# A change to a kernel

A Trainium2 kernel in raw Bass. Each change is traced through the code before it is run; then its result is given, and at the end why.

## The inputs

From the reference program:

~~~python
D_MODEL = 1024
BATCH = 1
SEQ = 1024
DEPTH = 2
CTX_LEN = 256
GRID_W = 64
HGRN_HEADS = 8
HGRN_HEAD_DIM = D_MODEL // HGRN_HEADS
CHUNK = 64
CONV_WIDTH = 3
FFN_HIDDEN = ((8 * D_MODEL + 3 * 256 - 1) // (3 * 256)) * 256
N_HGRN_LAYERS = (DEPTH + 1) // 2
N_CONV_LAYERS = DEPTH // 2
N_MOD = 6
EPS = 1e-6
F_FLOOR = 1e-6
kernel_name = "hybrid_hgrn2_shortconv_dit_trunk"
_drawn_inputs = setup_inputs
def setup_inputs(seed: int = 0) -> dict:
    key = jax.random.key(seed)
    ks = jax.random.split(key, 16)
    d = D_MODEL
    def nrm(k, shape, scale):
        return scale * jax.random.normal(k, shape, jnp.float32)
    return {
        "x": nrm(ks[0], (BATCH, SEQ, d), 1.0),
        "c": nrm(ks[1], (BATCH, d), 1.0),
        "ctx": nrm(ks[2], (BATCH, CTX_LEN, d), 1.0),
        "c_ctx": nrm(ks[3], (d,), 1.0),
        "ada_w": nrm(ks[4], (DEPTH, d, N_MOD * d), 0.5 * d ** -0.5),
        "ada_b": nrm(ks[5], (DEPTH, N_MOD * d), 0.01),
        "norm_w": 1.0 + nrm(ks[6], (DEPTH, 4, d), 0.05),
        "hgrn_w_in": nrm(ks[7], (N_HGRN_LAYERS, d, 5 * d), d ** -0.5),
        "hgrn_w_out": nrm(ks[8], (N_HGRN_LAYERS, d, d), d ** -0.5),
        "hgrn_gnorm": 1.0 + nrm(ks[9], (N_HGRN_LAYERS, HGRN_HEAD_DIM), 0.05),
        "hgrn_lb": 1.0 + nrm(ks[10], (N_HGRN_LAYERS, HGRN_HEADS * HGRN_HEAD_DIM), 0.5),
        "conv_w_in": nrm(ks[11], (N_CONV_LAYERS, d, 3 * d), d ** -0.5),
        "conv_w": nrm(ks[12], (N_CONV_LAYERS, CONV_WIDTH, d), CONV_WIDTH ** -0.5),
        "conv_w_out": nrm(ks[13], (N_CONV_LAYERS, d, d), d ** -0.5),
        "ffn_w_in": nrm(ks[14], (DEPTH, d, 2 * FFN_HIDDEN), d ** -0.5),
        "ffn_w_out": nrm(ks[15], (DEPTH, FFN_HIDDEN, d), FFN_HIDDEN ** -0.5),
    }
def setup_inputs(seed=0):
    import zlib
    import numpy as np
    out = dict(_drawn_inputs(seed))
    spreads = {}
    factors = {'ctx': 37.297, 'c_ctx': 26.881, 'hgrn_gnorm': 8.731}
    for name, (base, spread) in spreads.items():
        noise = np.random.default_rng([zlib.crc32(name.encode()), seed]).standard_normal(out[name].shape)
        drawn = base * np.exp(spread * noise) if base else spread * noise
        out[name] = __import__('jax').numpy.asarray(drawn.astype(out[name].dtype))
    for name, factor in factors.items():
        out[name] = (out[name] * factor).astype(out[name].dtype)
    return out
~~~

## The kernel

This version passes the check below. Parts that the changes do not touch are left out, as marked.

~~~python
from contextlib import ExitStack
import concourse.bass as bass
from concourse import mybir
F32 = mybir.dt.float32
F32R = mybir.dt.float32r
U8 = mybir.dt.uint8
ACT = mybir.ActivationFunctionType
ALU = mybir.AluOpType
P = 128
D = 1024
KB = D // P
SEQ, CTX = 1024, 256
# ... lines 13 to 18 left out
LAT = SEQ // P
# ... lines 20 to 59 left out
IN_TIME = (M2, M4, M5, M3, M1, M7), (M2, M4, M5, M3)
# ... lines 61 to 163 left out
def build_trunk(nc, x, ctx, cond, ada, ada_bias, norm_w, lb_raw, gnorm, conv_w,
# ... lines 165 to 286 left out
    with ctx_mgr:
# ... lines 288 to 750 left out
        def _(pe):
# ... lines 752 to 776 left out
            def turn_block(inst, block, half):
                n = block_turns(inst, block)[half]
                pe.wait_ge(S["diag_done"], D0[inst] + normed(inst).index(block) + 1)
                pe.wait_ge(S["modulated"], modulated_after(turn_before(n)))
                b = turn_bank(n)
                for i, kb in enumerate(turn_rows(half)):
                    mm = pe.matmul(bank(b, i * P, (i + 1) * P), chunk(stream(inst, block), kb),
                                   diag_of(inst, block), start=True, stop=True)
                mm.then_inc(S["turned"], 1)
# ... lines 786 to 901 left out
                                   start=True, stop=True)
                mm.then_inc(S["scan_full"], 1)
            def level(hh, i, part):
                b = scan_use(hh, U_LEVEL + 2 * i + part)
                pe.wait_ge(S["k_merged"], hh * 4 * LEVELS + 2 * (2 * i + part) + 2)
                for d in (FWD, BWD):
                    pe.wait_ge(scan_sem[d], hh * SCAN_STEPS + (1 if i == 0 else 5 * (i - 1) + 3 + 2 * part))
                for c in range(4 * part, 4 * part + 4):
                    mm = pe.matmul(bank(b, (c % 4) * P, (c % 4 + 1) * P), chunk(k_both, c),
                                   both(q_all, c * P, 1 << i), start=True, stop=True)
                mm.then_inc(S["scan_full"], 1)
            def key_transposes(hh, d, part):
                if part == 0:
                    pe.wait_ge(scan_sem[d], hh * SCAN_STEPS + SCAN_STEPS)
                transposes(hh, (U_KF, U_KB)[d] + part, k[d], state_chunks(d)[4 * part:4 * part + 4])
            def key_values(hh, d, part):
                pe.wait_ge(S["scan_evac"], hh * ACT_EVACS + (ACT_EVACS + 3 + 3 * d + part + 1))
                b = scan_use(hh, (U_KVF, U_KVB)[d] + part)
                for j, c in enumerate(state_chunks(d)[4 * part:4 * part + 4]):
                    mm = pe.matmul(bank(b, j * P, (j + 1) * P), k_tok[:, 4 * part + j, :], v_tok[:, c, :],
                                   start=True, stop=True)
                mm.then_inc(S["scan_full"], 1)
            def outputs(hh, part):
                pe.wait_ge(S["scores_evac"], hh * SCORE_EVACS + 2 * SCORE_EVACS)
                pe.wait_ge(S["last_scores"], hh * 4 + (credit["last_scores"] + 4))
                for d in (FWD, BWD):
                    pe.wait_ge(state_sem[d], hh * STATE_OPS + 2 * STATE_OPS)
                b = scan_use(hh, U_O + part)
                for c in range(4 * part, 4 * part + 4):
                    dst = bank(b, (c % 4) * P, (c % 4 + 1) * P)
                    pe.matmul(dst, v_tok[:, CCH + c, :], scores[:, c, :], start=True, stop=False)
                    pe.matmul(dst, state[FWD][:, c, :], chunk(qd[FWD], c), start=False, stop=False)
                    mm = pe.matmul(dst, state[BWD][:, c, :], chunk(qd[BWD], c), start=False, stop=True)
                mm.then_inc(S["scan_full"], 1)
            def output_sums(hh, part):
                pe.wait_ge(S["o_squared"], hh * 2 + (credit["o_squared"] + part + 1))
                b = scan_use(hh, U_BC + part)
                pe.matmul(bank(b), ones[:, 0:1].broadcast_to([P, P]), o_sq[:, cols_of(part)], start=True, stop=True
                          ).then_inc(S["scan_full"], 1)
            def rows_products(f, dst, place, c, kb, tb, first, last):
                hi, lo = place
                tokens, cols = slice(tb % 4 * P, (tb % 4 + 1) * P), cols_of(c)
                of_hi, of_lo = (part[tb // 4][:, kb, tokens] for part in mix_halves[f])
                begin = pe.matmul(dst, of_hi, hi[:, cols], start=first, stop=False)
                pe.matmul(dst, of_hi, lo[:, cols], start=False, stop=False)
                return begin, pe.matmul(dst, of_lo, hi[:, cols], start=False, stop=last)
            def projection_rows(f, kb, n0, places):
                panel_begin(n0 + kb)
                for tb in range(2):
                    for c in range(2):
                        begin, mm = rows_products(f, bank(2 * tb + c), places[kb], c, kb, tb, kb == 0, kb == KB - 1)
                        if tb == c == 0:
                            begin.then_inc(S["panel_started"], 1)
                        if kb == KB - 1 and c == 1:
                            mm.then_inc(S["proj_full"], 1)
                        yield
            def projection_blocks(sub, inst, places):
                f = sub // 2
                pe.wait_ge(S["row_ready"], sub + 1)
                for tb in range(2, LAT):
                    pe.wait_ge(S["proj_evac"], LAT * (sub // 2) + tb - 1)
                    if f == 0:
                        for half in range(2):
                            turn_block(inst, tb - 2, half)
                        for c in range(2):
                            dst = bank(2 * (tb % 2) + c)
                            pe.matmul(as_blocks(dst), ident[:, :], part_of(tb, c), start=True, stop=False)
                            _, mm = rows_products(f, dst, places[KB - 1], c, KB - 1, tb, False, True)
                        mm.then_inc(S["proj_full"], 1)
                        continue
                    for kb in range(KB):
# ... lines 973 to 983 stand in the diff
                    panel_begin(N_HGRN_OUT + kb)
                    pe.wait_ge(S["mix_split"], early(0, kb) + 1)
                    for tb in (2, 3):
                        for c in range(2):
                            begin, mm = rows_products(0, bank(2 * (tb % 2) + c), hgrn_rows[kb], c, kb, tb,
                                                      kb == 0, kb == KB - 2)
                            if tb == 2 and c == 0:
                                begin.then_inc(S["panel_started"], 1)
                            if kb == KB - 2:
                                mm.then_inc(S["part_full"], 1)
                            yield
                out_rows(0, 6)
                for i, (tb, c) in enumerate(PARTS[4:] + [(0, 0), (0, 1), (1, 0), (1, 1)]):
                    pe.wait_ge(S["part_evac"], i + 1)
                    if tb >= 4:
                        pe.wait_ge(S["mix_split"], early(1, KB - 2) + 1)
                    for kb in range(KB - 1):
                        _, mm = rows_products(0, bank(2 * (tb % 2) + c), hgrn_rows[kb], c, kb, tb, kb == 0,
                                              tb >= 4 and kb == KB - 2)
                        if kb == KB - 2:
                            mm.then_inc(S["part_full" if tb >= 4 else "fill_done"], 1)
                        yield
            def head(gemm_of, parity, scan_of, first=False):
                hg, hs = gemm_of, scan_of
                def context_block(i, ci):
                    pe.wait_ge(S["ctx_evac"], hg * 3 + (ci + 1))
                    for kb in range(KB):
                        _, mm = products(ctx_out, ring[(parity + i) % 2], kb, hc_hi[:, kb, :], hc_lo[:, kb, :],
                                         kb == 0, kb == KB - 1)
                    mm.then_inc(S["ctx_full"], 1)
                def first_pair():
                    for slot in range(2):
                        panel_begin(N_HEADS + slot)
                    for half in range(2):
                        for kb in range(KB):
                            pe.wait_ge(S["h_ready"], 12 * half + 2 * (kb // 2) + 2)
                            for slot in range(2):
                                begin, mm = products(bank(2 * half + slot), ring[slot], kb, h_hi[:, kb, cols_of(half)],
                                                     h_lo[:, kb, cols_of(half)], kb == 0, kb == KB - 1)
                                if (half, kb, slot) in ((0, 0, 0), (1, KB - 1, 1)):
                                    begin.then_inc(S["panel_started"], 1)
                                if kb == KB - 1:
                                    mm.then_inc(S["gemm_full"], 1)
                            if half == 0 and kb < 7:
                                turn(0, 5 + kb)
                            elif half == 1 and kb < 2:
                                turn(0, 18 + kb)
                        if half == 0:
                            for t in range(12, 15):
                                turn(0, t)
                            pe.wait_ge(S["h_ready"], 12)
                            context_block(0, 0)
                            turn(0, 15)
                            turn(0, 16)
                            context_block(1, 1)
                            turn(0, 17)
                def steps():
                    if hg is None:
                        yield from fill()
                        return
                    for i in range(HEAD_PANELS):
                        if first and i < 2:
                            if i == 0:
                                first_pair()
                            continue
                        n, o = hg * HEAD_PANELS + (N_HEADS + i), hg * 10 + (O_HEADS + 2 * i)
                        yield from gemm_blocks(n, o, ring[(parity + i) % 2], (parity + i) % 2, normed_half)
                        if i in (0, 1, 3):
                            context_block(i, {0: 0, 1: 1, 3: 2}[i])
                    ada_sums(hg)
                it = steps()
# ... lines 1055 to 1134 left out
            def ffn(f):
# ... lines 1136 to 1168 left out
                def product(k, slot, kind, b, first=False, turns_at=()):
                    pe.wait_ge(S["unit_ready"], k + (k0 + 1))
                    of_hi, of_lo = xs[f][kind][:2]
                    for kb in range(4):
# ... lines 1173 to 1179 left out
                        if kb in turns_at:
                            turn_block(2 * f + 1, LAT - 1, turns_at.index(kb))
# ... lines 1182 to 1287 left out
        def _(act):
# ... lines 1289 to 1322 left out
            def turned_raw(inst, block):
                for half in range(2):
                    n = block_turns(inst, block)[half]
                    src = bank(turn_bank(n))
                    act.wait_ge(S["turned"], n + 1)
                    for i, kb in enumerate(turn_rows(half)):
                        c = inst * KB + kb
                        copy(raw_b[inst // 2][:, kb, block * P:(block + 1) * P], src[:, i * P:(i + 1) * P],
                             "modulated", ACT.Identity, scale=in_scale[:, c:c + 1],
                             bias=mods[:, 3 * KB * inst + kb:3 * KB * inst + kb + 1])
# ... lines 1333 to 1338 left out
            def x_highs(f, block, kinds=None):
                for kind, b in X_PARTS[f]:
                    if b == block and (kinds is None or kind in kinds):
                        x_high(f, kind, b)
# ... lines 1343 to 1527 left out
                    evacuate(2, 0, cols(q, 0), scale=head_scale[:, 0:1])
                    panel_high(3)
                merge_level(5)
                if hs is not None:
                    merge_keys(6, 0)
                if hg is not None:
                    evacuate(2, 1, cols(q, 1), scale=head_scale[:, 0:1])
                if hs is not None:
                    merge_keys(6, 1)
                if hs is not None:
                    b = 1 << LAST
                    for part in range(2):
                        src = bank(scan_bank(U_LEVEL + 2 * LAST + part)).rearrange("p (c t) -> p c t", t=P)
                        for d in (FWD, BWD):
                            rows, cs = slice(K_HALF[d] * b, K_HALF[d] * b + b), slice(Q_HALF[d] * b, Q_HALF[d] * b + b)
                            copy(scores[rows, 4 * part:4 * part + 4, cs], src[rows, :, cs], "last_scores")
                    if hg is None:
                        out_row_copy(0)
                        for i in (4, 5):
                            part_out(i)
                    for part in range(3):
                        key_tokens(FWD, part)
                    if hg is None:
                        part_out(6)
                    for part in range(3):
                        key_tokens(BWD, part)
                    if hg is None:
                        for i in (7, 8, 9):
                            part_out(i)
                if hg is not None:
                    if hs is not None:
                        act.wait_ge(S["scan_full"], hs * SCAN_USES + (SCAN_USES + U_V + 3))
                    evacuate(3, 0, cols(v_t, 0, CTX))
                    panel_high(4)
                    evacuate(3, 1, cols(v_t, 1, CTX))
                    evacuate_ctx(2, v_t[:, 0:CTX])
                if hs is not None:
                    for part in range(2):
                        b = scan_bank(U_O + part)
                        copy(cols(o_sq, part), bank(b), "o_squared", ACT.Square)
                    for part in range(2):
                        b = scan_bank(U_BC + part)
                        act.activation(cols(o_sq, part), bank(b), ACT.Sqrt, bias=eps[:, 0:1], scale=1.0 / P
                                       ).then_inc(S["ostd_ready"], 1)
                if hg is None:
                    for i in (10, 11):
                        part_out(i)
                if hg is not None:
                    if isinstance(hg, int) and hg == HEADS - 1:
                        for r in range(4):
                            row_high(r)
                    if hs is not None:
                        act.wait_ge(S["gs_ready"], hs + 1)
                    evacuate(4, 0, cols(g, 0))
                    if not last:
                        panel_high(5)
                    evacuate(4, 1, cols(g, 1))
            head(0, None, 0)
            with act.Fori(0, HEADS // 2 - 1) as i:
                head(i * 2 + 1, i * 2, 1)
                head(i * 2 + 2, i * 2 + 1, 0)
            head(HEADS - 1, HEADS - 2, 1, last=True)
            head(None, HEADS - 1, 0)
            for half in range(2):
                act.wait_ge(S["mix_ready"], credit["mix_ready"] + 2 * (KB - 1) + half + 1)
                copy(mix_halves[0][0][half][:, KB - 1, :], last_mix[:, half, :], "mix_hi")
            def projection(sub, inst):
                f = sub // 2
                if f == 1:
                    out_row_copy(sub)
                act.wait_ge(S["mods_ready"], 2 * inst)
# ... lines 1599 to 1610 stand in the diff
            def ffn(f):
                k0, sub = FFN_UNITS * f, 2 * f
                inst = sub + 1
                def c_of(u):
                    return c_sets[1 if isinstance(u, int) and u == 1 else 0]
                def copy_m2(u, b):
                    act.wait_ge(S["product_full"], product_at(f, u, M2) + 1)
                    if not isinstance(u, int) or u > 1:
                        act.wait_ge(S["hidden_ready"], u * 2 + (2 * PAIRS * f - 1))
                    copy(c_of(u)[:, 2, :], bank(b), "c_copied")
                    if not isinstance(u, int) or u > 1:
                        act.wait_ge(S["hidden_ready"], u * 2 + 2 * PAIRS * f)
                    copy(c_of(u)[:, 3, :], bank(b), "c_copied", scale=-1.0)
                def copy_m4(u, b):
                    act.wait_ge(S["product_full"], product_at(f, u, M4) + 1)
                    copy(c_of(u)[:, 0, :], bank(b), "c_copied")
                def copy_m3(u, b):
                    act.wait_ge(S["product_full"], product_at(f, u, M3) + 1)
                    copy(c_of(u)[:, 1, :], bank(b), "c_copied")
# ... lines 1630 to 1638 stand in the diff
                x_highs(f, LAT - 1, (M5, M3))
                first_high(f, 5)
                copy_m2(1, 2)
                copy_m4(1, 3)
                first_high(f, 6)
                if f == 0:
                    x_highs(f, LAT - 1, (M1, M7))
                    first_high(f, 7)
                else:
                    for kind in (M1, M7):
                        for b in LATE:
                            x_high(f, kind, b)
                        if kind == M1:
                            first_high(f, 7)
                copy_m3(0, 0)
                first_high(f, 8)
                gate_out(0, 1)
                first_high(f, 9)
                first_high(f, 10)
                gate_out(0, 0)
                first_high(f, 11)
                first_high(f, 12)
                copy_m3(1, 1)
                first_high(f, 13)
                gate_out(1, 1)
                def group_high(u, k, slot, l, loads):
                    nth, kind = l // PRODUCTS, l % PRODUCTS
                    unit = units[(slot + l) % 4]
                    freed = k + (k0 + freed_of(l - 4))
                    if nth < 2 and kind in SUMMED:
                        unit_high(f, k, unit, kind, *RAW_SLOTS[nth], summed_after(f, u + nth, kind), None)
                    elif nth < 2:
                        up, gate = RAW_SLOTS[nth]
                        at_raw = up if kind == M4 else gate
                        count = loads + 16 * ((2, 3)[nth])
                        unit_high(f, k, unit, kind, up, gate, freed, (at_raw, count))
                    else:
                        out_high(unit, l - 2 * PRODUCTS, (2, 0), freed, (loads + 48, loads + 64))
                def out_high(unit, part, slots, freed, counts):
                    act.wait_ge(S["unit_started"], freed)
                    act.wait_ge(S[f"raw_loaded{slots[part // 2]}"], counts[part // 2] + 16 * (FFN_RAWS // 3) * f)
                    copy(unit[0][:, :], out_part(part, slots), "unit_hi")
                def next_highs(u, k, slot, loads):
                    group_high(u, k, slot, 0, loads)
                    group_high(u, k, slot, 1, loads)
                def group(u, k, slot, b, loads, last=False):
                    for l in range(2 * PRODUCTS):
                        nth, kind = l // PRODUCTS, l % PRODUCTS
                        if kind == 1:
                            copy_m2(u + nth, (b + l - 1) % 4)
                        elif kind == 2:
                            copy_m4(u + nth, (b + l - 1) % 4)
                        elif kind == 3:
                            copy_m3(u + nth, (b + l - 1) % 4)
                        group_high(u, k, slot, l + 2, loads)
                        if kind == 4:
                            gate_out(u + nth, 1)
                        elif kind == 6:
                            gate_out(u + nth, 0)
                    for l in (16, 17):
                        group_high(u, k, slot, l, loads)
                    if not last:
                        next_highs(u + 2, k + GROUP_UNITS, (slot + 2) % 4, loads + 32)
                next_highs(2, 2 * PRODUCTS, 2, 0)
                gate_out(1, 0)
                group(2, 2 * PRODUCTS, 2, 2, 0)
                with act.Fori(0, (FFN_GROUPS - 3) // 2) as i:
                    for e in range(2):
                        group(i * 4 + (4 + 2 * e), i * (2 * GROUP_UNITS) + (2 * PRODUCTS + GROUP_UNITS * (1 + e)),
                              2 * e, 2 * e, i * 64 + (32 + 32 * e))
                k = FFN_UNITS - GROUP_UNITS - 4
# ... lines 1710 to 1767 left out
        @block.vector
        def _(dve):
            V = nc.vector
            def tt(dst, a, b, op, sem):
                V.tensor_tensor(dst, a, b, op).then_inc(S[sem], 1)
            for name in ("scores_evac", "state_f", "state_b", "o_gated", "mix_ready"):
                dve.sem_inc(S[name], credit[name])
            dve.sem_inc(S["partial_evac"], 4)
            dve.sem_inc(S["conv_done"], 5)
            dve.wait_ge(S["small_loaded"], 16 * 6)
            dve.wait_ge(S["params"], 1)
            one_layer = lb_exp[:, 0:KB]
            e = lb_exp[:, KB:2 * KB]
            inv = lb_exp[:, 2 * KB:3 * KB]
            tt(e, lbr[:, :], one_layer, ALU.subtract, "params")
            dve.wait_ge(S["params"], 3)
            V.reciprocal(inv, e).then_inc(S["params"], 1)
            dve.wait_ge(S["params"], 4)
            tt(e, e, inv, ALU.mult, "params")
            dve.wait_ge(S["params"], 5)
            tt(lb[:, :], e, e, ALU.subtract, "params")
            dve.wait_ge(S["params"], 6)
            V.tensor_scalar(one_minus_lb[:, :], lb[:, :], -1.0, 1.0, ALU.mult, ALU.add).then_inc(S["params"], 1)
            dve.wait_ge(S["params"], 7)
            V.tensor_scalar(q_scale[:, :], one_minus_lb[:, :], float(P) ** -0.5, None, ALU.mult
                            ).then_inc(S["params"], 1)
            def x_norm(inst, block):
                n = D0[inst] + normed(inst).index(block)
                c = slice(block, block + 1)
                dve.wait_ge(S["x_std_done"], n + 1)
                V.reciprocal(x_rstd[:, c], x_std[:, c]).then_inc(S["x_rstd_done"], 1)
                dve.wait_ge(S["x_rstd_done"], n + 1)
                i = normed(inst).index(block)
                ring_of = 6 if inst == 0 else 4
                if i >= ring_of:
                    dve.wait_ge(S["turned"], turned_after(inst, normed(inst)[i - ring_of]))
                elif inst > 0:
                    dve.wait_ge(S["turned"], T0[inst])
                V.tensor_scalar(diag_of(inst, block), ident[:, :], x_rstd[:, c], None, ALU.mult
                                ).then_inc(S["diag_done"], 1)
            def low(inst, t):
                dve.wait_ge(S["h_hi_done"], H0[inst] + t + 1)
                tt(turned_to(1, inst, t), modulated_of(inst, t).rearrange("p (k t) -> p k t", t=QUARTER),
                   turned_to(0, inst, t), ALU.subtract, "h_ready")
            def x_sums(f, block, kinds):
                for kind, b in X_SUMS[f]:
                    if b == block and kind in kinds:
                        dve.wait_ge(S["modulated"], raw_after(f, b))
                        one, other, op = x_terms(f, kind, b)
                        tt(x_part(f, kind, b, 2), one, other, op, "x_summed")
            def x_lows(f, block, kinds):
                for kind, b in X_PARTS[f]:
                    if b == block and kind in kinds:
                        dve.wait_ge(S["x_hi"], x_part_after(f, kind, b))
                        tt(x_part(f, kind, b, 1), x_source(f, kind, b), x_part(f, kind, b, 0),
                           ALU.subtract, "x_ready")
            def y_scale(sub, tb):
                n = LAT * sub + tb
                dve.wait_ge(S["y_std_done"], n + 1)
                V.reciprocal(y_rstd[:, tb:tb + 1], y_std[:, tb:tb + 1]).then_inc(S["y_rstd_done"], 1)
                dve.wait_ge(S["y_rstd_done"], n + 1)
                return y_rstd[:, tb:tb + 1]
            def projection(sub, inst):
                f = sub // 2
                p = LAT * f
                dve.wait_ge(S["row_ready"], sub + 1)
                for tb in range(LAT):
                    slot = xt_slots[f][tb % 4]
                    dve.wait_ge(S[f"x_loaded{tb % 4}"], (16, 64)[f] + 16 * (tb // 4 + 1))
                    V.scalar_tensor_tensor(proj_scaled[f][:, :], psum[:, 2 * (tb % 2) * HALF:2 * (tb % 2 + 1) * HALF],
                                           y_scale(sub, tb), out_row[:, :], ALU.mult, ALU.mult
# ... lines 1839 to 1849 stand in the diff
                for kb in range(KB):
                    src = ada_first[:, ADA_GROUP * 2 * i + kb // 2, (kb % 2) * HALF:(kb % 2 + 1) * HALF]
                    for cond_of in range(2):
                        acc = start_acc[:, i, cond_of, :]
                        weight = silu_cond[:, 2 * kb + cond_of:2 * kb + cond_of + 1]
                        if kb == 0:
                            V.tensor_scalar(acc, src, weight, None, ALU.mult).then_inc(S["start_step"], 1)
                        else:
                            dve.wait_ge(S["start_step"], 16 * i + 2 * kb + cond_of - 1)
                            V.scalar_tensor_tensor(acc, src, weight, acc, ALU.mult, ALU.add
                                                   ).then_inc(S["start_step"], 1)
            dve.wait_ge(S["consts"], 5)
            for tb in range(4):
                x_norm(0, tb)
            dve.wait_ge(S["ada_first_done"], 1)
            sums = ada_first_out.rearrange("p (m two) -> p two m", two=2)
            tt(mods[:, 0:2 * KB], sums[:, 0, :], bias[:, 0:2 * KB], ALU.add, "cmod_done")
            tt(cmods[:, :], sums[:, 1, :], bias[:, 0:2 * KB], ALU.add, "cmod_done")
            dve.wait_ge(S["cmod_done"], 2)
            def weigh(dst, scale, weights, sem):
                V.scalar_tensor_tensor(dst, scale, 1.0, weights, ALU.add, ALU.mult).then_inc(S[sem], 1)
            weigh(in_scale[:, 0:KB], mods[:, KB:2 * KB], nw[:, 0:KB], "cmod_done")
            weigh(in_scale[:, 4 * KB:5 * KB], cmods[:, KB:2 * KB], nw[:, 0:KB], "cmod_done")
            dve.wait_ge(S["cmod_done"], 4)
            def modulate(t):
                q, f = turns(0)[t]
                dve.wait_ge(S["turned"], t + 1)
                for kk in range(2):
                    kb = 2 * f + kk
                    c = (4 * KB if q == CTX_Q else 0) + kb
                    cols = slice(kk * QUARTER, (kk + 1) * QUARTER)
                    V.tensor_scalar(modulated_of(0, t)[:, cols], bank(turn_bank(t))[:, cols],
                                    in_scale[:, c:c + 1], (cmods if q == CTX_Q else mods)[:, kb:kb + 1],
                                    ALU.mult, ALU.add).then_inc(S["modulated_v"], 1)
            x_norm(0, LAT)
            x_norm(0, LAT + 1)
            for t in range(20):
                if t % 2 == 1:
                    modulate(t)
                if t == 11:
                    for tb in range(4, LAT):
                        x_norm(0, tb)
                if t > 0:
                    low(0, t - 1)
            low(0, 19)
            dve.wait_ge(S["masks_f32"], 1 + 4 * LEVELS)
            V.tensor_copy(masks[:, :, :], mask_f32[:, :, :]).then_inc(S["gates_done"], 1)
            def ada_rows(g, a, stage=0):
                if stage != 1:
                    dve.wait_ge(S[f"ada_loaded{a % 2}"], g * 32 + (16 * (a // 2 + 1) - 64 * stage))
                for t in range(2):
                    kb = 2 * a + t
                    if stage == 1:
                        dve.wait_ge(S[f"ada_half{t}"], g * 64 + (16 * (a + 1) - 64 * G_FFN))
                        src = ada_half[t][:, :]
                    else:
                        src = ada_raws[stage // 2][:, a % 2, t * HALF:(t + 1) * HALF]
                    weight = silu_cond[:, 2 * kb:2 * kb + 1]
                    if kb == 0:
                        dve.wait_ge(S["ada_summed"], g + 1)
                        V.tensor_scalar(ada_acc[:, :], src, weight, None, ALU.mult).then_inc(S["ada_step"], 1)
                    else:
                        dve.wait_ge(S["ada_step"], g * 8 + kb)
                        V.scalar_tensor_tensor(ada_acc[:, :], src, weight, ada_acc[:, :],
                                               ALU.mult, ALU.add).then_inc(S["ada_step"], 1)
            def ada_bias_add(g):
                dve.wait_ge(S["ada_summed"], g + 2)
                cols = bass.ds(g * ADA_GROUP + ADA_START, ADA_GROUP)
                tt(mods[:, cols], ada_out, bias[:, cols], ALU.add, "ada_evac")
            def head(gemm_of, scan_of):
                hg, hs = gemm_of, scan_of
# ... lines 1921 to 2011 left out
                    if hg is not None:
                        for a in range(2, ADA_GROUP):
                            ada_rows(hg, a)
                    dve.wait_ge(S["gs_ready"], hs + 1)
                    for part in range(2):
                        use = scan_bank(U_O + part)
                        half = halves_of[part]
                        dve.wait_ge(S["o_squared"], hs * 2 + (credit["o_squared"] + part + 1))
                        tt(half, bank(use).unsqueeze(1), half, ALU.mult, "o_gated")
                    for part in range(2):
                        half = halves_of[part]
                        dve.wait_ge(S["ostd_ready"], hs * 2 + (credit["ostd_ready"] + part + 1))
                        rstd = o_sq[:, part * HALF:(part + 1) * HALF]
                        V.reciprocal(rstd, rstd).then_inc(S["orstd_ready"], 1)
                        dve.wait_ge(S["orstd_ready"], hs * 2 + part + 1)
                        tt(half, half, rstd.unsqueeze(1), ALU.mult, "mix_ready")
                elif hg is not None:
                    scale_of_head()
                    for a in range(ADA_GROUP):
                        ada_rows(hg, a)
                if hg is not None:
                    ada_bias_add(hg)
            head(0, None)
            with dve.Fori(0, HEADS // 2 - 1) as i:
                head(i * 2 + 1, i * 2)
                head(i * 2 + 2, i * 2 + 1)
            head(HEADS - 1, HEADS - 2)
            dve.wait_ge(S["ada_evac"], HEADS)
            tt(out_scale[:, 0:KB], mods[:, 2 * KB:3 * KB], nw[:, KB:2 * KB], ALU.mult, "mods_ready")
            weigh(in_scale[:, KB:2 * KB], mods[:, 4 * KB:5 * KB], nw[:, 2 * KB:3 * KB], "mods_ready")
            tt(out_scale[:, KB:2 * KB], mods[:, 5 * KB:6 * KB], nw[:, 3 * KB:4 * KB], ALU.mult, "mods_ready")
            head(None, HEADS - 1)
            def ffn(f):
                p0 = PARTIALS * f
                y, xt = ys[f], xt_end[f]
                def c_of(u):
                    return c_sets[1 if isinstance(u, int) and u == 1 else 0]
                def add(u, a, b):
                    kind, dst, copied = ((M4, 2, (M4, 0)), (M3, 3, (M3, 0)), (M5, 1, (M3, 0)), (M5, 0, (M4, 0)),
                                         (M1, 0, None), (M1, 3, None), (M7, 0, None), (M6, 3, None))[a - 1]
                    if copied is not None:
                        dve.wait_ge(S["c_copied"], copied_after(f, u, *copied))
                    else:
                        dve.wait_ge(S["c_added"], added_after(f, u, (4, 2, 5, 6)[a - 5]))
                    dve.wait_ge(S["product_full"], product_at(f, u, kind) + 1)
                    c = c_of(u)[:, dst, :]
                    tt(c, c, bank(b), ALU.subtract if a == 4 else ALU.add, "c_added")
                def hidden_part(u, block, half):
                    cols = cols_of(half)
                    done = u * 2 + (2 * PAIRS * f + half + 1)
                    up, gate = c_of(u)[:, 2 + half, :], c_of(u)[:, half, :]
                    hi, lo = hidden_of(block)
                    dve.wait_ge(S["c_added"], added_after(f, u, (1, 8)[half]))
                    dve.wait_ge(S["gate_ready"], u * 2 + (2 * PAIRS * f + 2 - half))
                    tt(up, up, gate, ALU.mult, "hidden_done")
                    dve.wait_ge(S["hidden_done"], done)
                    V.tensor_copy(hi[:, cols], up).then_inc(S["hidden_hi_done"], 1)
                    dve.wait_ge(S["hidden_hi_done"], done)
                    tt(lo[:, cols], up, hi[:, cols], ALU.subtract, "hidden_ready")
                def pair(u, block, b):
                    for a, l in ((1, 1), (2, 2), (3, 3), (4, 3), (5, 4), (6, 4), (7, 5)):
                        add(u, a, (b + l) % 4)
                    hidden_part(u, block, 0)
                    add(u, 8, (b + 6) % 4)
                    hidden_part(u, block, 1)
                def add_partials(grp, first=False):
                    dve.wait_ge(S["partial_evac"], grp * 16 + (p0 + 4))
                    for idx in range(16):
                        dst = y[:, idx % LAT, cols_of(idx // LAT)]
                        dve.wait_ge(S["partial_full"], grp * 16 + (p0 + idx + 1))
                        if first:
# ... lines 2083 to 2090 stand in the diff
                if f == 0:
                    x_sums(f, LAT - 1, (M1, M7))
                    add(1, 1, 3)
                    x_lows(f, LAT - 1, (M1, M7))
                else:
                    for kind in (M1, M7):
                        for b in LATE:
                            x_sums(f, b, (kind,))
                        if kind == M1:
                            add(1, 1, 3)
                        for b in LATE:
                            x_lows(f, b, (kind,))
                for a, n in ((2, 4), (3, 5), (4, 5), (5, 6), (6, 6), (7, 7)):
                    add(0, a, n % 4)
                for slot in range(4):
                    dve.wait_ge(S[f"kept{slot}"], 64 * f + 32)
                hidden_part(0, 0, 0)
                add(0, 8, 0)
                hidden_part(0, 0, 1)
                for a, n in ((2, 9), (3, 10), (4, 10), (5, 11), (6, 11), (7, 12)):
                    add(1, a, n % 4)
                hidden_part(1, 1, 0)
                add(1, 8, 1)
                hidden_part(1, 1, 1)
                for nth in range(2):
                    pair(2 + nth, 2 + nth, (2 + PRODUCTS * nth) % 4)
                add_partials(0, True)
                with dve.Fori(0, (FFN_GROUPS - 3) // 2) as i:
                    for e in range(2):
                        u, b = i * 4 + (4 + 2 * e), 2 * e
                        if f == 0 and e == 0:
                            ada_rows(i + G_FFN, 0, 1)
                        pair(u, 2 * e, b)
                        if f == 0:
                            ada_rows(i + G_FFN, (1, 3)[e], 1)
                        pair(u + 1, 2 * e + 1, (b + PRODUCTS) % 4)
                        if f == 0 and e == 1:
                            ada_bias_add(i + G_FFN)
                        add_partials(i * 2 + (1 + e))
                        if f == 0 and e == 0:
                            ada_rows(i + G_FFN, 2, 1)
                for nth in range(2):
                    pair(PAIRS - 2 + nth, nth, PRODUCTS * nth % 4)
                if f == 0:
                    dve.wait_ge(S["ada_evac"], G_CONV)
                    weigh(in_scale[:, 2 * KB:3 * KB], mods[:, 7 * KB:8 * KB], nw[:, 4 * KB:5 * KB], "mods_ready")
                sub = 2 * f + 1
                first = PARTIALS - 16 + p0
                def add_last(tb, c):
                    u = 2 * tb + c
                    dst = y[:, tb, cols_of(c)]
                    dve.wait_ge(S["partial_full"], first + u + 1)
                    dve.wait_ge(S["partial_evac"], first + u + 4)
                    tt(dst, dst, bank(u % 4), ALU.add, "partial_evac")
                dve.wait_ge(S["row_ready"], sub + 1)
                for tb in range(LAT):
                    if tb % 2 == 0:
                        dve.wait_ge(S[f"x_loaded{tb // 2}"], (64, 112)[f])
                    add_last(tb, 0)
                    if f == 0 and tb in (4, 6):
                        for t in range(2 * tb - 8, 2 * tb - 4):
                            low(2, t)
                    if f == 0 and tb > 0:
                        x_norm(2, tb - 1)
                    add_last(tb, 1)
                    V.scalar_tensor_tensor(y[:, tb, :], y[:, tb, :], y_scale(sub, tb), out_row[:, :],
                                           ALU.mult, ALU.mult).then_inc(S["y_scaled"], 1)
                    dve.wait_ge(S["y_scaled"], LAT * f + tb + 1)
                    tt(xt[:, tb, :], xt[:, tb, :], y[:, tb, :], ALU.add, "x_updated")
                if f == 0:
                    for t in range(8, 12):
# ... lines 2162 to 2219 left out
        kb, m = w.shape[0] // P, w.shape[1] // parts // P
# ... lines 2221 to 2249 left out
~~~

## The check

Each version is built for the chip and then run in the instruction-level simulator with its race detector on. The run must end, and the outputs must be finite and agree with the reference within bounds. A version can fail by a data race, a semaphore race, a deadlock, NaN or inf, wrong values, a read of memory that it has not written, or a refusal by the build. The simulator fills memory that was never written with NaN and refuses most reads of bytes that still belong to an earlier tile.

## Change 1, to the kernel above

~~~diff
--- before.py
+++ after.py
@@ -973,11 +973,14 @@
                         for c in range(2):
                             _, mm = rows_products(f, bank(2 * (tb % 2) + c), places[kb], c, kb, tb,
                                                   kb == 0, kb == KB - 1)
-                        if kb in (0, 1):
-                            turn_block(inst, tb - 2, kb)
+                        if tb == 2 and kb < 2:
+                            turn_block(inst, 0, kb)
+                        if kb in (5, 6):
+                            turn_block(inst, tb - 1, kb - 5)
                     mm.then_inc(S["proj_full"], 1)
-                for half in range(2):
-                    turn_block(inst, LAT - 2, half)
+                if f == 0:
+                    for half in range(2):
+                        turn_block(inst, LAT - 2, half)
             def fill():
                 pe.wait_ge(S["gemm_evac"], 4 + O_CONV)
                 for kb in range(KB - 1):
@@ -1599,12 +1602,12 @@
                 for tb in range(LAT):
                     act.wait_ge(S["proj_full"], LAT * f + tb + 1)
                     y_norm(sub, tb, psum[:, 2 * (tb % 2) * HALF:2 * (tb % 2 + 1) * HALF], junk_proj[f])
-                    if tb >= 2:
-                        turned_raw(inst, tb - 2)
+                    if tb > 0:
+                        turned_raw(inst, tb - 1)
                     act.wait_ge(S["x_updated"], LAT * sub + tb + 1)
                     x_norm(inst, tb, junk_proj[f])
-                    if tb >= 2:
-                        x_highs(f, tb - 2, IN_TIME[f])
+                    if tb > 0:
+                        x_highs(f, tb - 1, IN_TIME[f])
                     if tb in (4, 6):
                         for k in (tb - 4, tb - 3):
                             first_high(f, k)
@@ -1630,9 +1633,7 @@
                 def gate_out(u, half):
                     act.wait_ge(S["c_added"], added_after(f, u, (7, 3)[half]))
                     copy(c_of(u)[:, half, :], c_of(u)[:, half, :], "gate_ready", ACT.Silu)
-                turned_raw(inst, LAT - 2)
                 first_high(f, 4)
-                x_highs(f, LAT - 2, IN_TIME[f])
                 copy_m2(0, 0)
                 turned_raw(inst, LAT - 1)
                 copy_m4(0, 1)
@@ -1839,11 +1840,11 @@
                                            ).then_inc(S["proj_evac"], 1)
                     dve.wait_ge(S["proj_evac"], p + tb + 1)
                     tt(slot[:, :], slot[:, :], proj_scaled[f][:, :], ALU.add, "x_updated")
-                    if tb >= 2:
-                        x_sums(f, tb - 2, IN_TIME[f])
+                    if tb > 0:
+                        x_sums(f, tb - 1, IN_TIME[f])
                     x_norm(inst, tb)
-                    if tb >= 2:
-                        x_lows(f, tb - 2, IN_TIME[f])
+                    if tb > 0:
+                        x_lows(f, tb - 1, IN_TIME[f])
             dve.wait_ge(S["silu_done"], 1)
             for i in range(2):
                 dve.wait_ge(S[f"ada_first{2 * i}"], 16)
@@ -2083,8 +2084,6 @@
                             V.tensor_copy(dst, bank(4 + idx % 4)).then_inc(S["partial_evac"], 1)
                         else:
                             tt(dst, dst, bank(4 + idx % 4), ALU.add, "partial_evac")
-                x_sums(f, LAT - 2, IN_TIME[f])
-                x_lows(f, LAT - 2, IN_TIME[f])
                 add(0, 1, 1)
                 x_sums(f, LAT - 1, (M3,))
                 x_lows(f, LAT - 1, (M5, M3))
~~~

### Trace

1. Hunks in order.
- PE `projection_blocks`, f=1 path: turns of block 0 stay at tb=2, kb 0 and 1; turns of block tb-1 go at kb 5 and 6. It touches `turn_bank(n)`, `diag_done`, `modulated`, `turned`.
- PE tail: the turn of block 6 stays after the loop only for f=0.
- ACT `projection`, both f: `turned_raw` and `x_highs` go from tb-2 (tb>=2) to tb-1 (tb>0). It touches `raw_b`, x parts, `modulated`, `x_hi`.
- ACT `ffn` head: `turned_raw(inst, 6)` and `x_highs(f, 6)` are removed.
- DVE `projection`: `x_sums`/`x_lows` shift to tb-1 (`x_summed`, `x_ready`).
- DVE `ffn` head: the block 6 calls are removed.

2. PE, f=1 coverage. The loop is tb=2..7. At tb=2: kb 0,1 turn block 0 halves 0,1; kb 5,6 turn block 1 halves 0,1. At tb=3: block 2. At tb=5: block 4. At tb=7: block 6. The tail is skipped, and `turn_block(2 * f + 1, LAT - 1, ...)` in `ffn` does block 7. Each block 0..7 is turned once, halves in order, so `turned` climbs as n+1 expects.

3. PE, f=0 coverage. The branch `if f == 0` turns tb-2 at the top and continues, giving 0..5, and the tail gives 6. The new lines inside the kb loop are never reached for f=0. The f=0 schedule on PE is therefore unchanged while ACT and DVE are shifted. Does ACT then wait for a turn that PE issues only after something ACT has yet to do?

4. f=0, first trips. ACT at tb=1 waits `proj_full >= 2`, does `y_norm`, then `turned_raw(inst, 0)` waits for both halves of block 0. PE reaches that turn at tb=2 after `proj_evac >= 1`, `diag_done` of block 0 and `modulated_after(turn_before(n))`. `proj_evac` 1 comes from DVE tb=0, which needs `y_std_done` from ACT tb=0. `diag_done` of block 0 comes from DVE `x_norm(inst, 0)`, needing only ACT's tb=0 `x_norm`. Nothing comes from ACT past tb=1's turned_raw, so the chain closes.

5. f=0, middle trip. ACT tb=4 needs block 3 turned. PE turns it at the top of tb=5 after `proj_evac >= 4`, that is DVE blocks 0..3, and after DVE's `x_norm(inst, 3)` in trip 3. DVE trip 3 first needs `x_sums` of block 2, whose `modulated` comes from ACT trip 3, an earlier trip. Bank reuse needs evacuation of an earlier turn, done by ACT in trips up to 3 in the same block order. No cycle.

6. f=0, last trip. ACT tb=7 waits `proj_full >= 8`, then block 6. PE does the tail turn directly after that `proj_full`, with `diag_done` of 6 from DVE trip 6. DVE trip 7 evacuates after `y_std_done`, which ACT gives before `turned_raw`; then `x_sums(f, 6)` waits for `modulated` from ACT. Finite chain.

7. f=1, first trips. Thresholds are `proj_evac >= 8 + tb - 1`. ACT tb=1 needs block 0 turned, done by PE in tb=2 at kb 0,1 after `proj_evac >= 9`. PE at tb=2, kb=5 then needs `diag_done` of block 1. DVE trip 1 gives it after `x_sums(f, 0)` (needs ACT's `turned_raw(inst, 0)`, now possible) and after ACT `x_norm(inst, 1)`. ACT does that right after `x_updated` from DVE. PE needs no `proj_full 11` consumer for this. Chain closes.

8. f=1, tb=4 and tb=7. PE at kb 5 needs `diag_done` of block 3 (or 6), made in DVE trip 3 (or 6). That trip needs ACT's `turned_raw` of block 2 (or 5), whose turn PE issued in its own tb=3 (or 6) before that trip's `proj_full`. ACT trip 7 finds block 6 turned already before `proj_full` 16. No engine waits on a later trip of itself.

9. ACT against DVE inside one trip tb. ACT: y_norm, turned_raw(tb-1), wait x_updated, x_norm, x_highs(tb-1). DVE: evacuate, x_updated, x_sums(tb-1), x_norm, x_lows(tb-1). `x_sums` waits ACT's turned_raw, before which ACT needs nothing of x_sums. DVE's `x_norm` waits `x_std_done`, issued before ACT's x_highs, which may wait `x_summed`, already issued. `x_lows` waits `x_hi` last. All consistent.

10. Do counted waits still name the right increments? Blocks still go 0..6 with `IN_TIME[f]`, then block 7 and late kinds. Removing the ffn calls leaves order 0..6, 7 on `modulated`, `x_hi`, `x_summed`, `x_ready`. At f=0, tb=7 the parts of block 6 precede `first_high(f, 4)` instead of following it; the counter that first_high bumps is left out, but x parts use `x_hi` through `x_part_after`, and their mutual order stands.

11. Diag ring. `x_norm` of block i>=4 waits `turned_after` block i-4. DVE trip 4 needs block 0 turned, long done. PE reads `diag_of` for block tb-1 while DVE writes that of tb, a different slot of four. The x slot of block tb-1 is reloaded only for block tb+3; its DMA wait is left out, yet turns come no later than before, so reads end no later relative to it.

12. PSUM. Product banks are `2 * (tb % 2) + c`, 0..3. A turn between kb steps uses `start=True`; the Trainium skill's PSUM page says that clears written-bits only in the output's own bank and quadrants. Would block tb-1's bank be one of the open accumulation banks? `turn_bank` is left out. The passing code interleaves turns of blocks 0..5 at kb 0 and 1 with product banks of either parity open in alternate trips, and only block 6 newly lies inside a group. Reuse is gated by `modulated_after(turn_before(n))` with unchanged n order, a completion count from ACT. The printed lines show no overlap.

13. Buffer timing. `raw_b` and x parts of block tb-1 are now written after `proj_full` tb+1, when PE may read mix tokens of block tb+1. Block 6 lands before the loop ends, next to `junk_proj[f]` and `proj_scaled[f]`. Their addresses are left out. The kinds delayed for f=1 (M1, M7 over `LATE`) remain delayed, while the four in time were already written while mix was being read. Block 6 against junk or scaled space is the undecided point; no printed line shows sharing.

14. Data order of the new accesses: the PE read of block tb-1's stream follows `diag_done`, behind ACT's `x_std_done`, behind `x_updated`. ACT's read of the bank follows `turned >= n + 1`. Every operand is the same kind as before on the same engine.

15. Forecast: no cycle, miscount or unordered access follows from the printed lines. The riskiest new access is ACT's `turned_raw(inst, 6)` in trip 7, closed by `act.wait_ge(S["turned"], n + 1)` and PE's tail turn or the kb 5,6 turn. The remaining doubt is hidden aliasing of block 6's space. The version is expected to pass.

Verdict before the run: it passes the check (chance of passing: 76 in 100).

### Result

The version passed the check. It also gave the right result on a Trainium2 chip.

## Why change 1 passed

A near version deadlocked:

~~~text
DeadlockException: Deadlock detected!
simulate(): machine quiescent with 24 timeline(s) still parked — deadlock:
  core 0 I-1150: parked on SemWait { wait: SyncWait { sync_type: semaphore, id: 142, ant_name: Some("turned"), wait_mode: sem_ge_imm, wait_value: Some(54), wait_reg: None }, receive_overhead_ns: 0 }
  core 0 I-13084: parked on SemWait { wait: SyncWait { sync_type: semaphore, id: 142, ant_name: Some("turned"), wait_mode: sem_ge_imm, wait_value: Some(53), wait_reg: None }, receive_overhead_ns: 8 }
[cut]
~~~

From that version to this one:

~~~diff
--- before.py
+++ after.py
@@ -974,4 +974,6 @@
                             _, mm = rows_products(f, bank(2 * (tb % 2) + c), places[kb], c, kb, tb,
                                                   kb == 0, kb == KB - 1)
+                        if tb == 2 and kb < 2:
+                            turn_block(inst, 0, kb)
                         if kb in (5, 6):
                             turn_block(inst, tb - 1, kb - 5)
~~~

The riskiest place is block 0 of the f == 1 path. With the shift, `turn_block(inst, tb - 1, kb - 5)` first runs at tb = 2 and so starts at block 1. The loop then covers blocks 1 to 6. Block 0 is turned only by `if tb == 2 and kb < 2:` with `turn_block(inst, 0, kb)`.

ACT needs that turn in its trip 1. `turned_raw(inst, 0)` waits `act.wait_ge(S["turned"], n + 1)` before ACT reaches `x_norm(inst, 1)`. PE's kb 5 turn of block 1 waits `diag_done`, which DVE raises only after that ACT norm. With the two lines the chain runs one way: PE turns block 0, ACT copies it and norms block 1, DVE builds the diagonal, PE turns block 1.

The near version differs only by those two lines and parks on `turned` at 53 and 54. These are likely the two halves of block 0 in the last instance, never turned. The message does not name the engines, and 53 is likely ACT's wait. The f == 0 path still turns blocks 0 to 5 at the top and block 6 in the tail, so ACT's earlier wait is met there too. The deciding rule comes from the code: a counted wait needs every turn below it issued without depending on anything the waiter does only after that wait. The version also gave the right result on a chip.

The trace in hindsight. Step 2, with step 7, decided it: step 2 lists block 0 at kb 0 and 1 of tb = 2 and finds each block turned once, and step 7 shows ACT trip 1 depends on that turn. The recount agrees: `proj_evac` 9 at tb = 2 for f = 1, and 4 at tb = 5 for f = 0. Steps 10, 11, 12 and 13 rested partly on left-out lines: the counter of `first_high`, the slot reload wait, `turn_bank`, and the addresses behind `junk_proj` and `raw_b`. The passing run found no fault there in the simulator, and the chip result was right, but neither shows the hidden addresses. Step 15 names block 6 in trip 7 as riskiest, while the near version's run points to block 0.

To carry over. When a software-pipelined step moves from tb-2 to tb-1 in a loop that starts at tb = 2, list every block the producer issues, and check that the first one still has an issuer ahead of any wait that depends on its consumer.
